# A change to a kernel

A Trainium2 kernel in Tile. Each change is traced through the code before it is run; then its result is given, and at the end why.

## The inputs

From the reference program:

~~~python
D_MODEL = 1024
BATCH = 1
SEQ = 256
DEPTH = 2
GRID_W = 64
CTX_LEN = 256
EPS = 1e-6
N_MOD = 9
D_FF = 2816
CONV_A_W = 256
CONV_A_K = 3
SGU_W = 256
SGU_GROUPS = 4
SGU_GROUP_W = SGU_W // SGU_GROUPS
CHUNK = 128
DA_HEADS = 4
DA_HEAD_DIM = 64
DA_W = DA_HEADS * 2 * DA_HEAD_DIM
ROPE_BASE = 10000.0
ROPE_NF = DA_HEAD_DIM // 4
Q_BLOCK = 128
CONF_W = 256
CONF_K = 31
N_BRANCH = 4
A_OFF = 0
B_OFF = A_OFF + 3 * CONV_A_W
Q_OFF = B_OFF + 2 * SGU_W
K_OFF = Q_OFF + DA_W
V_OFF = K_OFF + DA_W
D_OFF = V_OFF + DA_W
G_OFF = D_OFF + 2 * CONF_W
IN_COLS = G_OFF + N_BRANCH * D_MODEL
kernel_name = "hybrid_gated_mixers_dit_block"
_drawn_inputs = setup_inputs
def setup_inputs(seed: int = 0) -> dict:
    key = jax.random.key(seed)
    ks = iter(jax.random.split(key, 32))
    def nrm(shape, scale):
        return scale * jax.random.normal(next(ks), shape, jnp.float32)
    L, D = DEPTH, D_MODEL
    return {
        "x": nrm((BATCH, SEQ, D), 1.0),
        "c": nrm((BATCH, D), 1.0),
        "ctx": nrm((BATCH, CTX_LEN, D), 1.0),
        "c_ctx": nrm((D,), 1.0),
        "w_ada": nrm((L, D, N_MOD * D), 0.5 * D ** -0.5),
        "b_ada": nrm((L, N_MOD * D), 0.02),
        "norm_g": 1.0 + nrm((L, 3, D), 0.02),
        "ffn1_w1": nrm((L, D, D_FF), D ** -0.5),
        "ffn1_w3": nrm((L, D, D_FF), D ** -0.5),
        "ffn1_w2": nrm((L, D_FF, D), D_FF ** -0.5),
        "ffn2_w1": nrm((L, D, D_FF), D ** -0.5),
        "ffn2_w3": nrm((L, D, D_FF), D ** -0.5),
        "ffn2_w2": nrm((L, D_FF, D), D_FF ** -0.5),
        "w_in": nrm((L, D, IN_COLS), D ** -0.5),
        "conv_a_w": nrm((L, CONV_A_K, CONV_A_W), CONV_A_K ** -0.5),
        "w_a_out": nrm((L, CONV_A_W, D), CONV_A_W ** -0.5),
        "sgu_w": nrm((L, SGU_GROUPS, CHUNK, CHUNK), CHUNK ** -0.5),
        "sgu_b": nrm((L, SGU_GROUPS, CHUNK), 0.02),
        "w_b_out": nrm((L, SGU_W, D), SGU_W ** -0.5),
        "lam_p": nrm((L, 4, DA_HEAD_DIM), 0.1),
        "subln_g": 1.0 + nrm((L, 2 * DA_HEAD_DIM), 0.02),
        "w_c_out": nrm((L, DA_W, D), DA_W ** -0.5),
        "conf_dw": nrm((L, CONF_K, CONF_W), CONF_K ** -0.5),
        "conf_db": nrm((L, CONF_W), 0.02),
        "conf_ln_g": 1.0 + nrm((L, CONF_W), 0.02),
        "conf_ln_b": nrm((L, CONF_W), 0.02),
        "w_d_out": nrm((L, CONF_W, D), CONF_W ** -0.5),
        "w_o": nrm((L, D, D), D ** -0.5),
        "final_g": 1.0 + nrm((D,), 0.02),
    }
def setup_inputs(seed=0):
    import zlib
    import numpy as np
    out = dict(_drawn_inputs(seed))
    spreads = {}
    factors = {'norm_g': 4.042,
     'sgu_b': 41.232,
     'lam_p': 8.0,
     'subln_g': 64.0,
     'conf_db': 55.934,
     'conf_ln_g': 64.0,
     'conf_ln_b': 64.0,
     'final_g': 7.633}
    for name, (base, spread) in spreads.items():
        noise = np.random.default_rng([zlib.crc32(name.encode()), seed]).standard_normal(out[name].shape)
        drawn = base * np.exp(spread * noise) if base else spread * noise
        out[name] = jnp.asarray(drawn.astype(out[name].dtype))
    for name, factor in factors.items():
        out[name] = (out[name] * factor).astype(out[name].dtype)
    return out
~~~

## The kernel

This version passes the check below.

~~~python
import itertools
from contextlib import ExitStack
import numpy as np
import concourse.bass as bass
import concourse.tile as tile
from concourse import mybir
from concourse._compat import with_exitstack
from concourse.masks import make_identity
F32 = mybir.dt.float32
F32R = mybir.dt.float32r
BF16 = mybir.dt.bfloat16
I32 = mybir.dt.int32
AF = mybir.ActivationFunctionType
ALU = mybir.AluOpType
PSUM = bass.MemoryType.PSUM
P = 128
D = 1024
KD = D // P
SEQ = 256
T = 2 * SEQ
DEPTH = 2
D_FF = 2816
KF = D_FF // P
CW = 256
CONF_K = 31
PAD = CONF_K // 2
HEADS = 4
EPS = 1e-6
NRAW, NW, NA = 6, 3, 36
NMM, NT2 = 3, 5
AHEAD, KEEP_LATE, ADA_LATE = 33, 200, 100
BACK, FRONT = 4, 3
JOIN = 2
HK = 3
DLAG = 2
LOADS = 2
ADA_FROM = 3
CONV = {1: 10, 2: 12}
SUBS = ((0, 8), (8, 16), (16, 22))
GC = float(np.sqrt(2.0 / np.pi))
LAM_INIT = [0.8 - 0.6 * float(np.exp(-0.3 * l)) for l in range(DEPTH)]
X_ = slice(0, SEQ)
C_ = slice(SEQ, T)
ALL = slice(0, T)
def f32(ap):
    return ap.bitcast(F32)
@with_exitstack
def backbone(ctx: ExitStack, tc: tile.TileContext, a: dict, out: bass.AP):
    nc = tc.nc
    pin = [False]
    class Engine:
        def __init__(self, e):
            self.e = e
        def __getattr__(self, name):
            f = getattr(self.e, name)
            if not pin[0]:
                return f
            def g(*x, **y):
                return tc.keep_in_program_order(f(*x, **y))
            return g
    V, S, G, PE, SP = (Engine(e) for e in (nc.vector, nc.scalar, nc.gpsimd, nc.tensor, nc.sync))
    cst = ctx.enter_context(tc.tile_pool(name="cst", bufs=1))
    act = ctx.enter_context(tc.tile_pool(name="act", bufs=1))
    wts = ctx.enter_context(tc.tile_pool(name="wts", bufs=1))
    tmp = ctx.enter_context(tc.tile_pool(name="tmp", bufs=1))
    sml = ctx.enter_context(tc.tile_pool(name="sml", bufs=1))
    psm = ctx.enter_context(tc.tile_pool(name="psm", bufs=NMM, space=PSUM))
    psx = ctx.enter_context(tc.tile_pool(name="psx", bufs=7 - NMM, space=PSUM))
    pst = ctx.enter_context(tc.tile_pool(name="pst", bufs=1, space=PSUM))
    n_ = [0]
    def nm(s):
        n_[0] += 1
        return f"{s}_{n_[0]}"
    def T2(dt=F32, tag="t2", bufs=NT2):
        return tmp.tile([P, T] if dt is not BF16 else [P, 2, T], dt, tag=tag, bufs=bufs, name=nm(tag))
    def A2(dt=F32R):
        return act.tile([P, T], dt, tag="a2", bufs=NA, name=nm("a2"))
    def HL(n):
        if 2 * n > T:
            return A2(), A2()
        t = A2()
        return t[:, :n], t[:, n:2 * n]
    def small(shape, dt=F32, tag="s", bufs=4):
        return sml.tile(shape, dt, tag=tag, bufs=bufs, name=nm(tag))
    def pmm():
        return psm.tile([P, T], F32, tag="mm", name=nm("mm"))
    def pax():
        return psx.tile([P, T], F32, tag="ax", name=nm("ax"))
    def pstat():
        return pst.tile([P, T], F32, tag="st", name=nm("st"))
    mhalf = cst.tile([P, 4], F32, name="mhalf")
    G.memset(mhalf, -0.5)
    s32 = cst.tile([P, KD, 32], F32, name="s32")
    G.memset(s32, 0.0)
    ident = cst.tile([P, P], F32, name="ident")
    make_identity(nc, ident)
    ones = cst.tile([P, 1], F32, name="ones")
    G.memset(ones, 1.0)
    cs = cst.tile([P, KD, 2], F32, name="cs")
    SP.dma_start(cs, a["cs"])
    X = [act.tile([P, T], F32, tag="X", bufs=KD, name=f"X{k}") for k in range(KD)]
    for k in range(KD):
        SP.dma_start(X[k], a["xT"][k])
    def cload(name, shape):
        t = cst.tile(shape, F32, name=f"c_{name}")
        G.dma_start(t, a[name])
        return t
    b_ada = cload("b_ada", [P, DEPTH, 72, 2])
    norm_g = cload("norm_g", [P, DEPTH, 3, KD, 2])
    final_g = cload("final_g", [P, KD])
    rope = cload("rope", [P, 2, SEQ])
    conv_a = cload("conv_a", [P, DEPTH, 2, 3])
    conf_dw = cload("conf_dw", [P, DEPTH, 2, CONF_K])
    conf_v = cload("conf_v", [P, DEPTH, 3, 2])
    subln = cload("subln", [P, DEPTH])
    th = small([P, KD, 2], tag="sc")
    S.activation(th, cs, AF.Tanh, scale=0.5)
    V.tensor_scalar(th, th, 0.5, 0.5, ALU.mult, ALU.add)
    V.tensor_tensor(s32[:, :, 0:2], th, cs, ALU.mult)
    s_b = cst.tile([P, 2, D], F32, name="s_b")
    def silu_b():
        SP.dma_start(s_b, a["cs_b"])
        for s in range(2):
            for o in range(0, D, T):
                th = T2()
                S.activation(th, s_b[:, s, o:o + T], AF.Tanh, scale=0.5)
                V.tensor_scalar(th, th, 0.5, 0.5, ALU.mult, ALU.add)
                V.tensor_tensor(s_b[:, s, o:o + T], th, s_b[:, s, o:o + T], ALU.mult)
    nlam = cst.tile([P, DEPTH], F32, name="nlam")
    sg = cst.tile([P, DEPTH], F32, name="sg")
    def constants():
        pin[0] = True
        lam_p = T2().rearrange("p (l i d) -> p l i d", l=DEPTH, i=4)
        G.dma_start(lam_p, a["lam_p"])
        lt = T2()[:, :DEPTH * 128].rearrange("p (l i d) -> p l i d", l=DEPTH, i=2)
        V.tensor_tensor(lt, lam_p[:, :, 0::2, :], lam_p[:, :, 1::2, :], ALU.mult)
        ls = small([P, DEPTH, 2], tag="ls", bufs=1)
        V.tensor_reduce(ls, lt, mybir.AxisListType.X, ALU.add)
        S.activation(ls, ls, AF.Exp)
        V.tensor_tensor(nlam, ls[:, :, 1], ls[:, :, 0], ALU.subtract)
        for l in range(DEPTH):
            V.tensor_scalar(nlam[:, l:l + 1], nlam[:, l:l + 1], -LAM_INIT[l], None, ALU.add)
            V.tensor_scalar(sg[:, l:l + 1], subln[:, l:l + 1], 1 - LAM_INIT[l], None, ALU.mult)
        pin[0] = False
    mods = [cst.tile([P, 72, 2], F32, name=f"mod{l}") for l in range(DEPTH)]
    nrm_a = [[cst.tile([P, KD, 2], F32, name=f"na{l}{i}") for i in range(3)] for l in range(DEPTH)]
    nrm_b = lambda l, i: mods[l][:, 3 * i * KD:(3 * i + 1) * KD, :]
    gate = [[cst.tile([P, KD, 2], F32, name=f"gt{l}{i}") for i in range(3)] for l in range(DEPTH)]
    def raw_load(src, n, ahead=AHEAD):
        r = wts.tile([P, 1024], F32, tag="raw", bufs=NRAW, name=nm("raw"))
        with tc.high_priority(offset=ahead):
            SP.dma_start(r[:, :n], src)
        return r
    class Weights(list):
        wide = 1024
    def split_to(hi, lo, r, o, n, prio=AHEAD, eng=None):
        with tc.high_priority(offset=prio):
            S.copy(hi[:, :n], r[:, o:o + n])
            step = T if eng is None else SEQ
            for q in range(0, n, step):
                e = min(n, q + step)
                (eng or V).tensor_tensor(lo[:, q:e], r[:, o + q:o + e], f32(hi[:, q:e]), ALU.subtract)
        return hi, lo
    def split(r, o, n, eng=None, prio=AHEAD):
        hi = wts.tile([P, 1024], F32R, tag="whi", bufs=NW, name=nm("whi"))
        lo = wts.tile([P, 1024], F32R, tag="wlo", bufs=NW, name=nm("wlo"))
        return Weights([split_to(hi, lo, r, o, n, prio, eng)])
    kept = {}
    def half_tiles(r, prio):
        w = Weights(split_to(A2(), A2(), r, x, T, prio) for x in range(0, 1024, T))
        w.wide = T
        return w
    def keep(key, src, n=2048):
        for o in range(0, n, 1024):
            r = raw_load(src[:, o:o + 1024], 1024)
            kept.setdefault(key, []).append(half_tiles(r, -KEEP_LATE))
    def pair(key, src, pinned=False):
        if key in kept:
            return kept[key]
        rs = [raw_load(src[:, o:o + 1024], 1024) for o in (0, 1024)]
        pin[0] = pinned
        ws = [split(r, 0, 1024) for r in rs]
        pin[0] = False
        return ws
    def mm3(ps, lhs, rhs, start, stop):
        (lh, ll), (rh, rl) = lhs, rhs
        PE.matmul(ps, lh, rh, start=start, stop=False)
        PE.matmul(ps, lh, rl, start=False, stop=False)
        PE.matmul(ps, ll, rh, start=False, stop=stop)
    def wk(w, k, n=P):
        i, o = divmod(k * n, w.wide)
        return tuple(x[:, o:o + n] for x in w[i])
    def cols(t, c):
        return t[0][:, c], t[1][:, c]
    def mods_ready(l, j, k):
        i, what = divmod(j, 3)
        v = mods[l][:, j * KD + k.start:j * KD + k.stop, :]
        if what == 1:
            V.scalar_tensor_tensor(nrm_a[l][i][:, k, :], v, 1.0, norm_g[:, l, i, k, :], ALU.add, ALU.mult)
        elif what == 2:
            V.tensor_scalar(gate[l][i][:, k, :], v, 1.0 if i == 1 else 0.25, None, ALU.mult)
    def ada_steps(l, js):
        for j in js:
            for k in range(KD):
                m = j * KD + k
                r = raw_load(a["w_ada"][l, m // 2][:, m % 2 * D:(m % 2 + 1) * D], D)
                with tc.high_priority(offset=-ADA_LATE):
                    for s in range(2):
                        junk = T2(BF16)
                        V.tensor_tensor_reduce(out=junk.rearrange("p a b -> p (a b)"),
                                               in0=r, in1=s_b[:, s, :], scale=1.0,
                                               scalar=0.0, op0=ALU.mult, op1=ALU.add,
                                               accum_out=mods[l][:, m, s:s + 1])
                yield
            v = mods[l][:, j * KD:(j + 1) * KD, :]
            V.tensor_tensor(v, v, b_ada[:, l, j * KD:(j + 1) * KD, :], ALU.add)
            mods_ready(l, j, slice(0, KD))
    def first_load(k):
        r = [A2(F32) for _ in range(4)]
        for x in range(4):
            SP.dma_start(r[x], a["w_ada0"][k][:, x * T:(x + 1) * T])
        return r, raw_load(a["ffn_a0"][k], 768, 0)
    def ada_first(k, r):
        ps = pax()
        for kk in range(KD):
            j = kk % 4
            PE.matmul(ps[32 * j:32 * j + 32, :256], s32[:, kk, :], r[kk // 2][:, kk % 2 * 256:(kk % 2 + 1) * 256],
                      start=kk < 4, stop=kk >= 4)
        sb = T2()
        S.copy(sb[:, :256], ps[:, :256])
        yield
        pt = pax()
        for b in range(2):
            PE.transpose(pt[:, b * P:(b + 1) * P], sb[:, b * P:(b + 1) * P], ident)
        m = small([P, 2, 2], tag="m0")
        V.tensor_reduce(m, pt[:, :256].rearrange("p (b j x) -> p b x j", b=2, j=4)[:, :, 0:2, :],
                        mybir.AxisListType.X, ALU.add)
        o = mods[0][:, 0:16, :].rearrange("p (j k) s -> p j k s", j=2)[:, :, k, :]
        V.tensor_tensor(o, m, b_ada[:, 0, 0:16, :].rearrange("p (j k) s -> p j k s", j=2)[:, :, k, :], ALU.add)
        mods_ready(0, 1, slice(k, k + 1))
    def rsqrt(v, n):
        y = small([P, n], tag=f"ry{n}")
        G.tensor_tensor(y, v, mhalf[:, :n], ALU.pow)
        return y
    def bcast(ps, col):
        PE.matmul(ps, col.to_broadcast([P, P]), ident, start=True, stop=True)
    sq_acc = {}
    def square_in(m, c):
        key = c.start
        if key not in sq_acc:
            sq_acc[key] = tmp.tile([P, SEQ], F32, tag="ssq", bufs=2, name=nm("ssq"))
            S.activation(sq_acc[key], X[m][:, c], AF.Square)
            return
        sq = T2()
        if m == KD - 1:
            V.tensor_tensor(sq[:, :SEQ], X[m][:, c], X[m][:, c], ALU.mult)
        else:
            S.activation(sq[:, :SEQ], X[m][:, c], AF.Square)
        V.tensor_tensor(sq_acc[key], sq[:, :SEQ], sq_acc[key], ALU.add)
    rms_out = []
    def rms(c, acc=None):
        if acc is None:
            acc = sq_acc.pop(c.start)
        nt = (c.stop - c.start) // P
        ps = pstat()
        for t in range(nt):
            PE.matmul(ps[:, t:t + 1], acc[:, t * P:(t + 1) * P], ones, start=True, stop=True)
        v = small([P, nt], tag="ms")
        V.tensor_scalar(v, ps[:, :nt], 1.0 / D, EPS, ALU.mult, ALU.add)
        y = rsqrt(v, nt)
        yield
        pb = pax()
        for t in range(nt):
            bcast(pb[:, t * P:(t + 1) * P], y[:, t:t + 1])
        rms_out.append(pb[:, :nt * P])
    def modulate(l, i, c, h, rb, k):
        s = c.start // SEQ
        t = T2()
        V.scalar_tensor_tensor(t[:, c], X[k][:, c], nrm_a[l][i][:, k, s:s + 1], rb, ALU.mult, ALU.mult)
        yield
        b = nrm_b(l, i)[:, k, s:s + 1]
        S.activation(h[k][0][:, c], t[:, c], AF.Identity, bias=b)
        V.scalar_tensor_tensor(h[k][1][:, c], t[:, c], b, f32(h[k][0][:, c]), ALU.add, ALU.subtract)
    def modulated(l, i, c, h):
        yield from rms(c)
        rb = rms_out.pop()
        for k in range(KD):
            for _ in modulate(l, i, c, h, rb, k):
                pass
            if k % HK == HK - 1:
                yield
    def h_tiles():
        return [tuple(act.tile([P, T], F32R, tag=f"h{x}", bufs=KD, name=nm("h" + x)) for x in "hl")
                for k in range(KD)]
    def residual(m, ps, l, i, c):
        for s in range(c.start // SEQ, c.stop // SEQ):
            xs = slice(s * SEQ, (s + 1) * SEQ)
            V.scalar_tensor_tensor(X[m][:, xs], ps[:, s * SEQ - c.start:(s + 1) * SEQ - c.start],
                                   gate[l][i][:, m, s:s + 1], X[m][:, xs], ALU.mult, ALU.add)
    def together(ws, h, cc):
        m = cc.stop - cc.start
        qs = [pmm() for _ in ws]
        for k in range(len(h)):
            for q, w in zip(qs, ws):
                mm3(q[:, :m], wk(w, k), cols(h[k], cc), k == 0, k == len(h) - 1)
        return qs
    def halves(c):
        return [slice(o, o + SEQ) for o in range(c.start, c.stop, SEQ)]
    pend = []
    def later(g):
        pend.append(g)
        return g
    def tick():
        for g in list(pend):
            try:
                next(g)
            except StopIteration:
                pend.remove(g)
    def settle(g):
        while g in pend:
            try:
                next(g)
            except StopIteration:
                pend.remove(g)
    def order(ms, c, front=0, back=0):
        if c.stop - c.start == SEQ:
            return [(m, c, True) for m in ms]
        x, y = halves(c)
        f, b = ms[:front], ms[len(ms) - back:]
        def apart(one):
            return [(m, x, True) for m in one] + [(m, y, m != one[-1]) for m in one[::-1]]
        return apart(f) + [(m, c, True) for m in ms[front:len(ms) - back]] + apart(b)
    class Norms:
        def __init__(self, l, i):
            self.l, self.i, self.h, self.g = l, i, None, {}
            self.left = {0: KD, SEQ: KD}
        def add(self, m, c):
            for hh in halves(c):
                square_in(m, hh)
                self.left[hh.start] -= 1
                if not self.left[hh.start]:
                    self.g[hh.start] = later(self.make(hh))
        def make(self, hh):
            self.h = self.h or h_tiles()
            return modulated(self.l, self.i, hh, self.h)
        def need(self, c):
            for hh in halves(c):
                if hh.start in self.g:
                    settle(self.g[hh.start])
            return self.h
    class Final(Norms):
        def __init__(self):
            self.h, self.g, self.left = None, {}, {0: KD}
            self.xg = [A2(F32).rearrange("p (k t) -> p k t", k=2) for _ in range(KD // 2)]
        def make(self, c):
            yield from rms(c)
            rb = rms_out.pop()
            for o in range(0, KD, 2):
                t = T2().rearrange("p (k t) -> p k t", k=2)
                V.tensor_tensor(t, self.xg[o // 2], rb.unsqueeze(1).to_broadcast([P, 2, SEQ]), ALU.mult)
                (SP if o % 4 else S).dma_start(out[:, o:o + 2, :], t)
        def add(self, m, c):
            super().add(m, c)
            S.mul(self.xg[m // 2][:, m % 2, :], X[m][:, c], final_g[:, m:m + 1])
    def swiglu(ps, g, cc):
        m = cc.stop - cc.start
        t = T2()
        S.activation(t[:, :m], ps[0][:, :m], AF.Tanh, scale=0.5)
        u = T2()
        V.scalar_tensor_tensor(u[:, :m], t[:, :m], 1.0, ps[0][:, :m], ALU.add, ALU.mult)
        V.tensor_tensor(u[:, :m], u[:, :m], ps[1][:, :m], ALU.mult)
        S.copy(g[0][:, cc], u[:, :m])
        V.tensor_tensor(g[1][:, cc], u[:, :m], f32(g[0][:, cc]), ALU.subtract)
    def ffn(l, f, src, c, nxt, ada=(), first=None, ahead=()):
        i = 2 * f
        pre = {}
        ada = iter(ada)
        for lo_j, hi_j in SUBS:
            g = {}
            js = list(range(lo_j, hi_j))
            if lo_j == 0 and first is not None:
                g = first()
                js = js[len(g):]
            g.update({j: HL(c.stop - c.start) for j in js})
            for j, cc, fresh in order(js, c, front=FRONT if lo_j == 0 and first is None else 0):
                h = src.need(cc)
                if c == X_ and lo_j == j == 0:
                    pre[2] = pair(None, a["ffn_a"][l, f, 2], True)
                if fresh:
                    w = pre.pop(j) if j in pre else pair(("ffn", j), a["ffn_a"][l, f, j])
                m = cc.stop - cc.start
                if lo_j == 0 and j < 2:
                    ps = together(w, h, cc)
                else:
                    ps = []
                    for y in range(2):
                        ps += together(w[y:y + 1], h, cc)
                        if first is not None or j >= ADA_FROM or lo_j:
                            next(ada, None)
                swiglu(ps, g[j], cc)
                if kept and cc.stop == c.stop and j == (0 if c == ALL else 1):
                    kept.clear()
                tick()
                if hi_j == KF and j >= hi_j - len(ahead):
                    ahead[j - hi_j]()
            nk = hi_j - lo_j
            last = hi_j == KF
            ws = {}
            qs = {}
            for n, (m, cc, fresh) in enumerate(order(list(range(KD)), c, back=BACK if last else 0)):
                for x in (range(JOIN) if n == 0 else (m,) if n >= JOIN and fresh else ()):
                    r = raw_load(a["ffn_b"][l, f, x][:, lo_j * P:hi_j * P], nk * P)
                    ws[x] = split(r, 0, nk * P)
                if n == 0:
                    qs = dict(enumerate(together([ws[x] for x in range(JOIN)], [g[lo_j + k] for k in range(nk)], cc)))
                q = qs.pop(m) if m in qs else together([ws[m]], [g[lo_j + k] for k in range(nk)], cc)[0]
                residual(m, q, l, i, cc)
                if last:
                    nxt.add(m, cc)
                else:
                    next(ada, None)
                tick()
        for _ in ada:
            pass
    def to_hl(src, n=T):
        hi, lo = HL(n)
        S.copy(hi[:, :n], src)
        V.tensor_tensor(lo[:, :n], src, f32(hi[:, :n]), ALU.subtract)
        return hi, lo
    def mix(l, nrm, c, nxt, ahead=()):
        n = c.stop - c.start
        ns = n // SEQ
        nt = n // P
        halves_c = halves(c)
        h = nrm.need(X_)
        W = SEQ + 2 * PAD
        def v3(x):
            return x[:, :n].rearrange("p (s t) -> p s t", t=SEQ)
        def feat(w, cc=c):
            return together([w], nrm.need(cc), cc)[0]
        def half(src, i):
            r = raw_load(src[:, 1024 * i:1024 * (i + 1)], 1024)
            return split(r, 0, 1024)
        cos, sin = rope[:, 0, :], rope[:, 1, :]
        swap = list(range(16, 32)) + list(range(16))
        def rotary(f, ps):
            S.copy(f, ps)
            rot = T2()
            V.stream_shuffle(rot[:, X_], f, swap)
            V.tensor_tensor(rot[:, X_], rot[:, X_], sin, ALU.mult)
            G.tensor_tensor(f, f, cos, ALU.mult)
            V.tensor_tensor(f, rot[:, X_], f, ALU.add)
        class Head:
            rows = (slice(0, 64), slice(64, P))
            def __init__(self, hd):
                self.hd = hd
                self.q = [HL(n) for _ in range(2)]
                for m in range(2):
                    G.memset(f32(self.q[m][1])[self.rows[1 - m], :n], 0.0)
                self.k = (A2(), A2())
                self.of = A2(F32)
            def put_q(self, ps, cc):
                w = cc.stop - cc.start
                src = ps
                if cc.start == 0:
                    f = T2()
                    rotary(f[:, X_], ps[:, X_])
                    self.split_q(f[:, X_], X_)
                    if cc.stop == T:
                        self.split_q(ps[:, C_], C_)
                else:
                    self.split_q(ps[:, :w], cc)
            def split_q(self, f, cc):
                for m in range(2):
                    own, other = self.rows[m], self.rows[1 - m]
                    hi, lo = self.q[m]
                    S.copy(hi[own, cc], f[own])
                    S.copy(hi[other, cc], f[own])
                    V.tensor_tensor(lo[own, cc], f[own], f32(hi[own, cc]), ALU.subtract)
            def put_k(self, ps, cc):
                parts = []
                if cc.start == 0:
                    f = T2()
                    rotary(f[:, X_], ps[:, X_])
                    parts.append((f[:, X_], X_))
                if cc.stop == T:
                    parts.append((ps[:, C_.start - cc.start:C_.stop - cc.start], C_))
                for p, x in parts:
                    for m in range(2):
                        own, other = self.rows[m], self.rows[1 - m]
                        S.copy(self.k[m][own, x], p[own])
                        V.tensor_tensor(self.k[m][other, x], p[own], f32(self.k[m][own, x]), ALU.subtract)
        heads = {}
        def qk_fill(hd):
            src = a["w_qk"][l, hd]
            w = pair(None, src)
            heads[hd] = H = Head(hd)
            H.put_q(feat(w[0]), c)
            yield
            H.put_k(feat(w[1], ALL), ALL)
            yield
        vv = [(A2(), A2()) for _ in range(4)]
        def values(cc):
            nrm.need(cc)
            ts = range(cc.start // P, cc.stop // P)
            pv = {t: pmm() for t in ts}
            for b in range(2):
                for s, w in enumerate(pair(("v", b), a["w_v"][l][:, 2048 * b:2048 * (b + 1)])):
                    for k2 in range(2):
                        k = 4 * b + 2 * s + k2
                        for t in ts:
                            mm3(pv[t], cols(h[k], slice(t * P, (t + 1) * P)), wk(w, k2, 512), k == 0, k == KD - 1)
                tick()
            for t in ts:
                S.copy(vv[t][0], pv[t])
                V.tensor_tensor(vv[t][1], pv[t], f32(vv[t][0]), ALU.subtract)
        def begin():
            heads[0] = H = Head(0)
            w = pair("qk", a["w_qk"][l, 0])
            q, k = together(w, nrm.need(X_), X_)
            H.put_q(q, X_)
            H.put_k(k, X_)
            tick()
            values(X_)
            w = pair("qk", a["w_qk"][l, 0])
            qk = together(w[-ns:], nrm.need(C_), C_)
            H.put_k(qk.pop(), C_)
            if qk:
                H.put_q(qk.pop(), C_)
            tick()
            values(C_)
            kept.clear()
        on = [None] * HEADS
        def unit(H, s, qt, at, es):
            qs, ks = (X_, ALL) if s == 0 else (C_, C_)
            nk = ks.stop - ks.start
            nkt = nk // P
            q0 = qs.start + qt * P
            sums = small([P, 2], tag="sums")
            nb = small([P, 2], tag="nb")
            sc = []
            for m in range(2):
                ps = pax()
                for j, q in enumerate(H.q[m]):
                    PE.matmul(ps[:, :nk], q[:, q0:q0 + P], H.k[m][:, ks], start=j == 0, stop=j == 1)
                V.tensor_reduce(nb[:, m:m + 1], ps[:, :nk], mybir.AxisListType.X, ALU.max)
                sc.append(ps)
            V.tensor_scalar(nb, nb, -0.125, None, ALU.mult)
            pr = []
            for m in range(2):
                p = T2()
                S.activation(p[:, :nk], sc[m][:, :nk], AF.Exp, bias=nb[:, m:m + 1], scale=0.125,
                             accum_out=sums[:, m:m + 1])
                pr.append(p)
            rc = small([P, 1], tag="rc")
            V.reciprocal(rc, sums[:, 1:2])
            V.tensor_scalar(rc, rc, nlam[:, l:l + 1], sums[:, 0:1], ALU.mult, ALU.mult)
            V.scalar_tensor_tensor(pr[1][:, :nk], pr[1][:, :nk], rc, pr[0][:, :nk], ALU.mult, ALU.add)
            V.tensor_scalar(es[:, qt:qt + 1], sums[:, 0:1], sums[:, 0:1], EPS, ALU.mult, ALU.mult)
            yield
            pt = pax()
            for t in range(nkt):
                PE.transpose(pt[:, t * P:(t + 1) * P], pr[1][:, t * P:(t + 1) * P], ident)
            for t2 in range(nkt // 2):
                src = pt[:, t2 * 256:t2 * 256 + 256].rearrange("p (t q) -> p t q", q=P)
                dst = [x.rearrange("p (t q) -> p t q", q=SEQ)[:, :, qt * P:(qt + 1) * P] for x in at[t2]]
                S.copy(dst[0], src)
                V.tensor_tensor(dst[1], src, f32(dst[0]), ALU.subtract)
            if qt == 0:
                return
            yield
            po = pax()[:, :SEQ]
            for t in range(nkt):
                va = cols(vv[ks.start // P + t], slice(H.hd * P, (H.hd + 1) * P))
                mm3(po, va, cols(at[t // 2], slice((t % 2) * SEQ, (t % 2 + 1) * SEQ)), t == 0, t == nkt - 1)
            sq = T2()
            S.activation(H.of[:, qs], po, AF.Identity, scale=sg[:, l:l + 1])
            S.activation(sq[:, X_], po, AF.Square)
            yield
            ps = pstat()
            for t in range(2):
                PE.matmul(ps[:, t:t + 1], sq[:, t * P:(t + 1) * P], ones, start=True, stop=True)
            v = small([P, 2], tag="ms")
            V.scalar_tensor_tensor(v, ps[:, :2], 1.0 / P, es, ALU.mult, ALU.add)
            y = rsqrt(v, 2)
            yield
            pb = pstat()
            for t in range(2):
                bcast(pb[:, t * P:(t + 1) * P], y[:, t:t + 1])
            V.tensor_tensor(H.of[:, qs], pb[:, :SEQ], H.of[:, qs], ALU.mult)
            if s == 0:
                on[H.hd] = HL(n)
            hi, lo = on[H.hd]
            S.copy(hi[:, qs], H.of[:, qs])
            V.tensor_tensor(lo[:, qs], H.of[:, qs], f32(hi[:, qs]), ALU.subtract)
        def gelu2(dst, ps, m):
            s1 = T2()
            S.activation(s1[:, :m], ps, AF.Square)
            V.scalar_tensor_tensor(s1[:, :m], s1[:, :m], 1 / 0.044715, ps, ALU.add, ALU.mult)
            S.activation(s1[:, :m], s1[:, :m], AF.Tanh, scale=0.044715 * GC)
            V.scalar_tensor_tensor(dst, s1[:, :m], 1.0, ps, ALU.add, ALU.mult)
        def ln_stats(z, mv, t2):
            for t in range(2):
                st = small([P, 6], tag="bn")
                V.bn_stats(st, z[:, t * 256:(t + 1) * 256])
                V.bn_aggr(mv[:, 2 * t2 + t, :], st)
        def ln_apply(zs, mv, eps):
            vr = small([P, nt], tag="ms")
            V.tensor_scalar(vr, mv[:, :, 1], eps, None, ALU.add)
            rs = rsqrt(vr, nt)
            for t in range(nt):
                zz = zs[t // 2][:, (t % 2) * 256:(t % 2 + 1) * 256]
                V.tensor_scalar(zz, zz, mv[:, t, 0:1], rs[:, t:t + 1], ALU.subtract, ALU.mult)
        vn, u2, yb = [], [], []
        ws_ = []
        def v_fill():
            r = raw_load(a["sgu_wT"][l], 512)
            ws_.append(Weights([split_to(A2(), A2(), r, 0, 512)]))
            w = pair(None, a["w_bv"][l])
            mv = small([P, nt, 2], tag="mv", bufs=2)
            zv = []
            for t2 in range(nt // 2):
                q = pmm()
                for t in range(2):
                    for k in range(KD):
                        tt = c.start + (2 * t2 + t) * P
                        mm3(q[:, t * 256:(t + 1) * 256], cols(h[k], slice(tt, tt + P)),
                            wk(w[k // 4], k % 4, 256), k == 0, k == KD - 1)
                z = A2(F32)
                gelu2(z, q, T)
                ln_stats(z, mv, t2)
                zv.append(z)
                yield
            ln_apply(zv, mv, 4 * EPS)
            vn.extend(to_hl(z) for z in zv)
        def u_fill():
            w = pair(None, a["w_bu"][l])
            for ct in range(2):
                q = feat(w[ct])
                u2.append(A2(F32))
                gelu2(u2[ct][:, :n], q[:, :n], n)
                yield
        def spatial():
            ws = ws_[0]
            sb = small([P, 2, P], tag="sgub", bufs=1)
            S.dma_start(sb, a["sgu_b"][l])
            for ct in range(2):
                sf = T2()
                for t2 in range(nt // 2):
                    ps = pax()
                    for t in range(2):
                        mm3(ps[:, t * 256:(t + 1) * 256],
                            cols(vn[t2], slice(t * 256 + ct * P, t * 256 + (ct + 1) * P)),
                            wk(ws, ct, 256), True, True)
                    for g in range(2):
                        rows = slice(64 * g, 64 * g + 64)
                        src = ps[rows].rearrange("p (t x) -> p t x", t=2)[:, :, g * P:(g + 1) * P]
                        dst = sf[rows, t2 * 256:(t2 + 1) * 256].rearrange("p (t x) -> p t x", t=2)
                        V.tensor_tensor(dst, src, sb[rows, ct:ct + 1, :].to_broadcast([64, 2, P]), ALU.add)
                V.scalar_tensor_tensor(sf[:, :n], sf[:, :n], 0.5, u2[ct][:, :n], ALU.mult, ALU.mult)
                yb.append(to_hl(sf[:, :n], n))
                yield
        dwh = small([P, 2, CONF_K], tag="dwh", bufs=1)
        pin[0] = True
        V.tensor_scalar(dwh, conf_dw[:, l], 0.5, None, ALU.mult)
        gb = small([P, 2, 2], tag="gb", bufs=1)
        V.tensor_scalar(gb, conf_v[:, l, 1:3, :], 0.5, None, ALU.mult)
        pin[0] = False
        accs, yd = [], []
        def padded():
            pd = tmp.tile([P, 2, W], F32, tag="pad", bufs=2, name=nm("pad"))
            G.memset(pd, 0.0)
            return pd
        def d_fill():
            for ct in range(2):
                w = pair(None, a["w_d"][l, ct])
                pa = feat(w[0])
                yield
                pb = feat(w[1])
                t = T2()
                S.activation(t[:, :n], pb[:, :n], AF.Tanh, scale=0.5)
                pd = padded()
                V.scalar_tensor_tensor(pd[:, :ns, PAD:PAD + SEQ], v3(t), 1.0, v3(pa), ALU.add, ALU.mult)
                accs.append(A2(F32))
                taps.append(taps_of(pd, v3(accs[ct]), ct))
                yield
        taps, done = [], []
        def taps_of(pd, acc, ct):
            for j in range(CONF_K):
                src = pd[:, :ns, j:j + SEQ]
                if j == 0:
                    V.tensor_scalar(acc, src, dwh[:, ct, 0:1], conf_v[:, l, 0, ct:ct + 1], ALU.mult, ALU.add)
                else:
                    V.scalar_tensor_tensor(acc, src, dwh[:, ct, j:j + 1], acc, ALU.mult, ALU.add)
                yield
        def convolve(m):
            for _ in range(m):
                while taps and next(taps[0], taps) is taps:
                    taps.pop(0)
        def conf_norm():
            mv = small([P, nt, 2], tag="mv", bufs=2)
            zts = []
            for t2 in range(nt // 2):
                pt = pax()
                for t in range(2):
                    for ct in range(2):
                        tt = 2 * t2 + t
                        PE.transpose(pt[:, t * 256 + ct * P:t * 256 + (ct + 1) * P],
                                     accs[ct][:, tt * P:(tt + 1) * P], ident)
                z = A2(F32)
                S.copy(z, pt)
                ln_stats(z, mv, t2)
                zts.append(z)
            ln_apply(zts, mv, EPS)
            yield
            for ct in range(2):
                pt = pax()
                for tt in range(nt):
                    PE.transpose(pt[:, tt * P:(tt + 1) * P],
                                 zts[tt // 2][:, (tt % 2) * 256 + ct * P:(tt % 2) * 256 + (ct + 1) * P], ident)
                t = T2()
                S.activation(t[:, :n], pt[:, :n], AF.Tanh, bias=gb[:, 1, ct:ct + 1], scale=gb[:, 0, ct:ct + 1])
                y = T2()
                S.activation(y[:, :n], pt[:, :n], AF.Identity, bias=gb[:, 1, ct:ct + 1], scale=gb[:, 0, ct:ct + 1])
                V.scalar_tensor_tensor(y[:, :n], t[:, :n], 1.0, y[:, :n], ALU.add, ALU.mult)
                yd.append(to_hl(y[:, :n], n))
                yield
        ya = []
        def a_fill():
            for ct in range(2):
                w = pair(None, a["w_a"][l, ct])
                pc = feat(w[0])
                cg = T2()
                S.copy(cg[:, :n], pc[:, :n])
                yield
                px = feat(w[1])
                pd = padded()
                V.tensor_tensor(pd[:, :ns, 1:1 + SEQ], v3(cg), v3(px), ALU.mult)
                acc = A2(F32)
                av = v3(acc)
                V.tensor_scalar(av, pd[:, :ns, 0:SEQ], conv_a[:, l, ct, 0:1], None, ALU.mult)
                for j in (1, 2):
                    V.scalar_tensor_tensor(av, pd[:, :ns, j:j + SEQ], conv_a[:, l, ct, j:j + 1], av,
                                           ALU.mult, ALU.add)
                yield
                pg = feat(half(a["w_a"][l, 2], ct))
                V.tensor_tensor(acc[:, :n], acc[:, :n], pg[:, :n], ALU.mult)
                ya.append(to_hl(acc[:, :n], n))
                yield
        begin()
        others = itertools.chain(v_fill(), u_fill(), a_fill())
        per = 1 if ns == 2 else 2
        for hd in range(HEADS):
            H = heads[hd]
            fill = qk_fill(hd + 1) if hd < HEADS - 1 else iter(())
            for s in range(ns):
                at = [(A2(), A2()) for _ in range(2 if s == 0 else 1)]
                es = small([P, 2], tag="es", bufs=6)
                for qt in range(2):
                    later(unit(H, s, qt, at, es))
                    tick()
                    for _ in range(per):
                        if next(fill, fill) is fill:
                            next(others, None)
        for _ in others:
            tick()
        later(spatial())
        for _ in d_fill():
            tick()
        def gate_of(w):
            q = feat(w)
            t = A2(F32)
            S.activation(t[:, :n], q[:, :n], AF.Tanh, scale=0.5)
            tick()
            return t
        def gated(w, kk, ys, t, tot):
            q = pax()
            for k, y in enumerate(ys):
                mm3(q[:, :n], wk(w, kk + k), cols(y, slice(0, n)), k == 0, k == len(ys) - 1)
            V.scalar_tensor_tensor(t[:, :n], t[:, :n], 1.0, q[:, :n], ALU.add, ALU.mult)
            if tot is not None:
                V.tensor_tensor(t[:, :n], t[:, :n], tot[:, :n], ALU.add)
            return t
        tots = []
        for m in range(KD):
            w = pair(None, a["w_g"][l, m][:, 0:2048])
            ts = [gate_of(w[0]), gate_of(w[1])]
            convolve(CONV[ns])
            ts.append(gate_of(half(a["w_g"][l, m], 2)))
            if m == 0:
                while len(pend):
                    tick()
            w = half(a["w_out"][l, m], 0)
            tot = None
            for b, ys in enumerate((ya, yb, on)):
                tot = gated(w, 2 * b, ys, ts[b], tot)
            tots.append(tot)
            if not taps and not done:
                done.append(later(conf_norm()))
        convolve(2 * CONF_K)
        if not done:
            done.append(later(conf_norm()))
        merged = []
        ts = []
        ahead = list(ahead)
        dos = []
        for m in range(KD + DLAG):
            if ns == 1 and m in (1, 3):
                dos.append(half_tiles(raw_load(a["w_do"][l, len(dos)], 1024), AHEAD))
            if m < KD:
                ts.append(gate_of(half(a["w_g"][l, m], 3)))
            if m == DLAG - 1:
                settle(done[0])
            m -= DLAG
            if m < 0:
                continue
            if ns == 2 and m % 4 == 0:
                w = split(raw_load(a["w_do"][l, m // 4], 1024), 0, 1024)
            elif ns == 1:
                w = dos[m // 4]
            tot = gated(w, 2 * (m % 4), yd, ts[m], tots[m])
            hi, lo = HL(n)
            S.activation(hi[:, :n], tot[:, :n], AF.Copy, scale=0.5)
            V.scalar_tensor_tensor(lo[:, :n], tot[:, :n], 0.5, f32(hi[:, :n]), ALU.mult, ALU.subtract)
            merged.append((hi, lo))
            if m % 4 == 3 and ahead:
                ahead.pop(0)()
        ws = {}
        for n, (m, cc, fresh) in enumerate(order(list(range(KD)), c, back=BACK)):
            lc = slice(cc.start - c.start, cc.stop - c.start)
            for x in (range(JOIN) if n == 0 else (m,) if n >= JOIN and fresh else ()):
                ws[x] = split(raw_load(a["w_o"][l, x], 1024), 0, 1024)
            if n == 0:
                qs = dict(enumerate(together([ws[x] for x in range(JOIN)], merged, lc)))
            q = qs.pop(m) if m in qs else together([ws[m]], merged, lc)[0]
            residual(m, q, l, 1, cc)
            nxt.add(m, cc)
            tick()
    n0 = Norms(0, 0)
    n0.h = h_tiles()
    def first():
        pin[0] = True
        loads = [first_load(k) for k in range(LOADS)]
        acc = A2(F32)
        S.activation(acc, X[0], AF.Square)
        for k in range(1, KD):
            sq = A2(F32)
            S.activation(sq, X[k], AF.Square)
            V.tensor_tensor(acc, sq, acc, ALU.add)
        norm = rms(ALL, acc)
        next(norm)
        ada = ada_first(0, loads[0][0])
        next(ada)
        next(ada, None)
        for _ in norm:
            pass
        rb = rms_out.pop()
        ps = [pmm() for _ in range(3)] + [pax() for _ in range(2)] + [pstat()]
        def ready(k):
            parts = [modulate(0, 0, c, n0.h, rb[:, c], k) for c in (X_, C_)]
            for g in parts:
                next(g)
            w = split(loads[k][1], 0, 768, G)
            for g in parts:
                next(g, None)
            return w
        w = ready(0)
        for k in range(KD):
            if k + LOADS < KD:
                loads.append(first_load(k + LOADS))
            steps = [lambda j=j: mm3(ps[j], wk(w, j), n0.h[k], k == 0, k == KD - 1) for j in range(6)]
            if k < KD - 1:
                ada = ada_first(k + 1, loads[k + 1][0])
                steps.insert(0, lambda: next(ada))
                steps.insert(2 if k else 3, lambda: next(ada, None))
            for f in steps:
                f()
            if k < KD - 1:
                w = ready(k + 1)
        pin[0] = False
        g = {j: (A2(), A2()) for j in range(3)}
        for j in range(3):
            swiglu(ps[2 * j:2 * j + 2], g[j], ALL)
        silu_b()
        constants()
        return g
    def for_ffn(l, f):
        return [lambda j=j: keep(("ffn", j), a["ffn_a"][l, f, j]) for j in range(2)]
    def for_mix(l):
        return [lambda: keep("qk", a["w_qk"][l, 0])] + [
            lambda b=b: keep(("v", b), a["w_v"][l][:, 2048 * b:2048 * (b + 1)]) for b in range(2)]
    n1, n2 = Norms(0, 1), Norms(0, 2)
    ffn(0, 0, n0, ALL, n1, ada_steps(0, range(2, 9)), first, for_mix(0))
    mix(0, n1, ALL, n2, for_ffn(0, 1))
    n3 = Norms(1, 0)
    ffn(0, 1, n2, ALL, n3, ada_steps(1, range(6)), None, for_ffn(1, 0))
    n4 = Norms(1, 1)
    ffn(1, 0, n3, ALL, n4, ada_steps(1, range(6, 9)), None, for_mix(1))
    n5 = Norms(1, 2)
    mix(1, n4, X_, n5, for_ffn(1, 1))
    fin = Final()
    ffn(1, 1, n5, X_, fin)
    fin.need(X_)
def _layout(i):
    f = lambda x: np.ascontiguousarray(x, dtype=np.float32)
    L = DEPTH
    g = {}
    cat = np.concatenate([i["x"][0], i["ctx"][0]], axis=0)
    g["xT"] = f(cat.T.reshape(KD, P, T))
    g["cs"] = f(np.stack([i["c"][0], i["c_ctx"]], -1).reshape(KD, P, 2).transpose(1, 0, 2))
    def kp(w, n):
        *b, K, M = w.shape
        w = w.reshape(*b, K // P, P, M // n, n)
        nb = len(b)
        w = np.moveaxis(w, (nb + 2, nb + 1), (nb, nb + 1))
        return w.reshape(*b, M // n, P, K // P * n)
    g["cs_b"] = f(np.broadcast_to(np.stack([i["c"][0], i["c_ctx"]]), (P, 2, D)))
    wa = i["w_ada"].reshape(L, KD, P, 9216)
    g["w_ada0"] = f(wa[0, ..., :2048].reshape(KD, P, 2, KD, P).transpose(3, 1, 0, 2, 4).reshape(KD, P, 2048))
    g["w_ada"] = f(i["w_ada"].transpose(0, 2, 1).reshape(L, 36, 2, P, D).transpose(0, 1, 3, 2, 4).reshape(L, 36, P, 2 * D))
    twice = lambda x: np.repeat(x[..., None], 2, axis=-1)
    g["b_ada"] = f(twice(i["b_ada"].reshape(L, 72, P).transpose(2, 0, 1)))
    g["norm_g"] = f(twice(i["norm_g"].reshape(L, 3, KD, P).transpose(3, 0, 1, 2)))
    g["final_g"] = f(i["final_g"].reshape(KD, P).T)
    g["ffn_a"] = f(np.stack([np.concatenate([kp(i[f"ffn{k}_w1"], P), kp(i[f"ffn{k}_w3"], P)], -1)
                             for k in (1, 2)], 1))
    g["ffn_a0"] = f(np.stack([i["ffn1_w1"][0, :, :384].reshape(KD, P, 3, P),
                              i["ffn1_w3"][0, :, :384].reshape(KD, P, 3, P)], 3).reshape(KD, P, 768))
    g["ffn_b"] = f(np.stack([kp(i[f"ffn{k}_w2"], P) for k in (1, 2)], 1))
    w = i["w_in"]
    t = kp(w, P)
    two = lambda x, y: np.concatenate([t[:, x], t[:, y]], -1)
    g["w_a"] = f(np.stack([two(2, 4), two(3, 5), two(0, 1)], 1))
    g["w_bu"] = f(two(6, 7))
    g["w_bv"] = f(kp(w[..., 1024:1280], 256)[:, 0])
    g["w_qk"] = f(np.stack([two(10 + j, 14 + j) for j in range(HEADS)], 1))
    g["w_v"] = f(kp(w[..., 2304:2816], 512)[:, 0])
    g["w_d"] = f(np.stack([two(22, 24), two(23, 25)], 1))
    g["w_g"] = f(np.concatenate([t[:, 26 + 8 * b:34 + 8 * b] for b in range(4)], -1))
    g["w_out"] = f(np.concatenate([kp(i[n], P) for n in ("w_a_out", "w_b_out", "w_c_out")], -1))
    d = kp(i["w_d_out"], P)
    g["w_do"] = f(np.concatenate([d[:, x::4] for x in range(4)], -1))
    g["w_o"] = f(kp(i["w_o"], P))
    g["sgu_wT"] = f(i["sgu_w"].transpose(0, 3, 1, 2).reshape(L, P, 512))
    g["sgu_b"] = f(np.repeat(i["sgu_b"].reshape(L, 2, 2, 1, P), 64, axis=3).reshape(L, 2, P, P).transpose(0, 2, 1, 3))
    g["conv_a"] = f(i["conv_a_w"].reshape(L, 3, 2, P).transpose(3, 0, 2, 1))
    g["conf_dw"] = f(i["conf_dw"].reshape(L, CONF_K, 2, P).transpose(3, 0, 2, 1))
    g["conf_v"] = f(np.stack([i["conf_db"], i["conf_ln_g"], i["conf_ln_b"]], 1).reshape(L, 3, 2, P).transpose(3, 0, 1, 2))
    g["subln"] = f(i["subln_g"].T)
    g["lam_p"] = f(np.broadcast_to(i["lam_p"], (P, L, 4, 64)))
    tok = np.arange(SEQ)
    inv = (10000.0 ** (-np.arange(16, dtype=np.float32) / np.float32(16))).astype(np.float32)
    d = np.arange(P) % 64
    pos = np.where((d // 32 == 0)[:, None], (tok // 64)[None], (tok % 64)[None]).astype(np.float32)
    ang = (pos * inv[d % 16][:, None]).astype(np.float32)
    sign = np.where((d % 32) // 16 == 0, -1.0, 1.0).astype(np.float32)[:, None]
    g["rope"] = f(np.stack([np.cos(ang), np.sin(ang) * sign], 1))
    return g
def kernel(**inputs):
    import concourse.bacc as bacc
    from concourse.bass_utils import run_bass_kernel_spmd
    nc = bacc.Bacc("TRN2", target_bir_lowering=False, num_devices=1)
    arrays = _layout({k: np.asarray(v) for k, v in inputs.items()})
    aps = {k: nc.dram_tensor(f"in_{k}", v.shape, F32, kind="ExternalInput").ap() for k, v in arrays.items()}
    out = nc.dram_tensor("out_xT", (P, KD, SEQ), F32, kind="ExternalOutput").ap()
    with tile.TileContext(nc) as tc:
        backbone(tc, aps, out)
    r = run_bass_kernel_spmd(nc, [{f"in_{k}": v for k, v in arrays.items()}], core_ids=[0])
    o = r.results[0]["out_xT"].reshape(P, KD, SEQ)
    return np.ascontiguousarray(o.transpose(2, 1, 0)).reshape(1, SEQ, D)
~~~

## The check

Each version is built for the chip and then run in the instruction-level simulator with its race detector on. The run must end, and the outputs must be finite and agree with the reference within bounds. A version can fail by a data race, a semaphore race, a deadlock, NaN or inf, wrong values, a read of memory that it has not written, or a refusal by the build. The simulator fills memory that was never written with NaN and refuses most reads of bytes that still belong to an earlier tile. Tile gives a tile its slot at its first write; tiles of one tag take their slots in the order in which the code first writes them, while other ready work may be reordered; a deadlock over slots is found when the kernel is built.

## Change 1, to the kernel above

~~~diff
--- before.py
+++ after.py
@@ -33,7 +33,7 @@
 JOIN = 2
 HK = 3
 DLAG = 2
-LOADS = 2
+LOADS = 3
 ADA_FROM = 3
 CONV = {1: 10, 2: 12}
 SUBS = ((0, 8), (8, 16), (16, 22))
@@ -98,15 +98,20 @@
     G.memset(ones, 1.0)
     cs = cst.tile([P, KD, 2], F32, name="cs")
     SP.dma_start(cs, a["cs"])
-    X = [act.tile([P, T], F32, tag="X", bufs=KD, name=f"X{k}") for k in range(KD)]
-    for k in range(KD):
-        SP.dma_start(X[k], a["xT"][k])
-    def cload(name, shape):
+    X2 = [act.tile([P, 2, T], F32, tag="X", bufs=KD // 2, name=f"X{k}") for k in range(KD // 2)]
+    for k in range(KD // 2):
+        SP.dma_start(X2[k], a["xT"][:, 2 * k:2 * k + 2, :])
+    X = [X2[k // 2][:, k % 2, :] for k in range(KD)]
+    late = []
+    def cload(name, shape, now=False):
         t = cst.tile(shape, F32, name=f"c_{name}")
-        G.dma_start(t, a[name])
+        if now:
+            G.dma_start(t, a[name])
+        else:
+            late.append((t, a[name]))
         return t
-    b_ada = cload("b_ada", [P, DEPTH, 72, 2])
-    norm_g = cload("norm_g", [P, DEPTH, 3, KD, 2])
+    b_ada = cload("b_ada", [P, DEPTH, 72, 2], True)
+    norm_g = cload("norm_g", [P, DEPTH, 3, KD, 2], True)
     final_g = cload("final_g", [P, KD])
     rope = cload("rope", [P, 2, SEQ])
     conv_a = cload("conv_a", [P, DEPTH, 2, 3])
@@ -118,14 +123,18 @@
     V.tensor_scalar(th, th, 0.5, 0.5, ALU.mult, ALU.add)
     V.tensor_tensor(s32[:, :, 0:2], th, cs, ALU.mult)
     s_b = cst.tile([P, 2, D], F32, name="s_b")
+    def late_loads():
+        SP.dma_start(s_b, a["cs_b"])
+        for t, src in late + list(zip(sgu_b, (a["sgu_b"][l] for l in range(DEPTH)))):
+            SP.dma_start(t, src)
     def silu_b():
-        SP.dma_start(s_b, a["cs_b"])
         for s in range(2):
             for o in range(0, D, T):
                 th = T2()
                 S.activation(th, s_b[:, s, o:o + T], AF.Tanh, scale=0.5)
                 V.tensor_scalar(th, th, 0.5, 0.5, ALU.mult, ALU.add)
                 V.tensor_tensor(s_b[:, s, o:o + T], th, s_b[:, s, o:o + T], ALU.mult)
+    sgu_b = [cst.tile([P, 2, P], F32, name=f"sgub{l}") for l in range(DEPTH)]
     nlam = cst.tile([P, DEPTH], F32, name="nlam")
     sg = cst.tile([P, DEPTH], F32, name="sg")
     def constants():
@@ -642,8 +651,7 @@
                 yield
         def spatial():
             ws = ws_[0]
-            sb = small([P, 2, P], tag="sgub", bufs=1)
-            S.dma_start(sb, a["sgu_b"][l])
+            sb = sgu_b[l]
             for ct in range(2):
                 sf = T2()
                 for t2 in range(nt // 2):
@@ -843,21 +851,28 @@
         loads = [first_load(k) for k in range(LOADS)]
         acc = A2(F32)
         S.activation(acc, X[0], AF.Square)
-        for k in range(1, KD):
+        for k in range(1, KD - 2):
             sq = A2(F32)
             S.activation(sq, X[k], AF.Square)
             V.tensor_tensor(acc, sq, acc, ALU.add)
-        norm = rms(ALL, acc)
-        next(norm)
+        norms = []
+        for c in (X_, C_):
+            for k in range(KD - 2, KD):
+                sq = A2(F32)
+                S.activation(sq[:, c], X[k][:, c], AF.Square)
+                V.tensor_tensor(acc[:, c], sq[:, c], acc[:, c], ALU.add)
+            norms.append(rms(c, acc[:, c]))
+            next(norms[-1])
         ada = ada_first(0, loads[0][0])
         next(ada)
+        rb = []
+        for g in norms:
+            next(g, None)
+            rb.append(rms_out.pop())
         next(ada, None)
-        for _ in norm:
-            pass
-        rb = rms_out.pop()
         ps = [pmm() for _ in range(3)] + [pax() for _ in range(2)] + [pstat()]
         def ready(k):
-            parts = [modulate(0, 0, c, n0.h, rb[:, c], k) for c in (X_, C_)]
+            parts = [modulate(0, 0, c, n0.h, rb[c.start // SEQ], k) for c in (X_, C_)]
             for g in parts:
                 next(g)
             w = split(loads[k][1], 0, 768, G)
@@ -868,6 +883,8 @@
         for k in range(KD):
             if k + LOADS < KD:
                 loads.append(first_load(k + LOADS))
+            elif k + LOADS == KD:
+                late_loads()
             steps = [lambda j=j: mm3(ps[j], wk(w, j), n0.h[k], k == 0, k == KD - 1) for j in range(6)]
             if k < KD - 1:
                 ada = ada_first(k + 1, loads[k + 1][0])
@@ -906,7 +923,7 @@
     L = DEPTH
     g = {}
     cat = np.concatenate([i["x"][0], i["ctx"][0]], axis=0)
-    g["xT"] = f(cat.T.reshape(KD, P, T))
+    g["xT"] = f(cat.T.reshape(KD, P, T).transpose(1, 0, 2))
     g["cs"] = f(np.stack([i["c"][0], i["c_ctx"]], -1).reshape(KD, P, 2).transpose(1, 0, 2))
     def kp(w, n):
         *b, K, M = w.shape
~~~

### Trace

1. The diff, in its order.
 - `LOADS` goes 2 → 3: three `first_load` groups (tags `a2`, `raw`) are issued up front.
 - `X` becomes four `[P, 2, T]` tiles, and `X[k]` is a view of `X2[k // 2]`; each load reads `a["xT"][:, 2k:2k+2, :]`.
 - `cload` defers all but `b_ada` and `norm_g` into `late`.
 - `late_loads` puts `s_b`, the deferred constants and `sgu_b` on SP. `silu_b` loses its DMA.
 - `sgu_b` becomes two `cst` tiles; the `sgub` tag in `sml` goes, with its DMA.
 - `first`: squares for chunks 6 and 7 are split per half, with two `rms` generators (`st`, `ms`, `ry2`, `ax`) instead of one, and `rb` is a list of two.
 - `late_loads` is called at `k + LOADS == KD`.
 - `_layout` transposes `xT`.

2. `X` layout. `cat.T.reshape(KD, P, T).transpose(1, 0, 2)` has shape (128, 8, 512), so `[:, 2k:2k+2, :]` is (128, 2, 512) and matches `X2[k]`. `X[5]` is `X2[2][:, 1, :]`, holding features 640..767, the same bytes as the old `xT[5]`. Partitions come from dim 0 on the SBUF side. Four tiles of 4096 B equal eight of 2048 B. This closes.

3. Deferred constants: who writes before the first read? `late_loads` runs in `first` at k = 5 (5 + 3 = 8). `constants()` reads `subln` and `silu_b()` reads `s_b` after the loop. `conf_dw`, `conf_v`, `rope`, `conv_a` and `sgu_b` are read in `mix`, and `final_g` in `Final`, later still. Inside the loop `mods_ready` reads `norm_g` and `ada_first` reads `b_ada`, both loaded at once with `True`. `late_loads` looks up `sgu_b` at call time, after its definition. In traced order every write precedes its read, and Tile derives the semaphores from that.

4. Space. The `cst` pool before the change, padded to 32 B: 32 + 1024 + 512 + 32 + 64 + 1152 + 384 + 32 + 2048 + 64 + 512 + 64 + 32 + 8192 + 32 + 32 + 1152 + 384 + 384 = 16128 B.
 `act`: 16384 + 73728 + 32768 = 122880. `wts`: 24576 + 24576 = 49152. `tmp`: 10240 + 2048 + 4608 = 16896. `sml`: about 2880 with `sgub`.
 The sum is 207936 B. The change adds 2048 and removes 1024, giving 208960 B. The Trainium skill (SBUF) puts usable space near 208 KiB, 212992 B, so about 4032 B remain. No space refusal is seen.

5. `a2` slots. Up front: 3 × 4 load tiles, `acc`, five `sq` for k = 1..5, and 2 × 2 half `sq`, which is 22 tiles of 36. The loop adds four each at k = 0..4. Load 6 at k = 3 would bring the running total to 38, but the `sq` tiles, `acc` and the four tiles of load 0 have had their last reads by then. `raw` holds at most about four of six. This gives no cycle by itself.

6. The new square code. `rms(c, acc[:, c])` has nt = 2, so `acc[:, t * P:...]` covers the 256-column view. `sq[:, c]` is written and read over the same columns. Each generator runs to its `yield` with the first `next`; the second `next(g, None)` allocates `pb`, broadcasts and appends to `rms_out`, and the pop follows at once. `rb[c.start // SEQ]` picks index 0 or 1, each `[P, 256]`, matching `X[k][:, c]`. Values are right.

7. The `st` bank. The first `rms` writes `ps`, and `V.tensor_scalar(v, ps[:, :nt], ...)` is its last read; the second `rms` then takes the single slot, and its own read frees it for `ps[5] = pstat()`. Nothing later is needed to release either. This closes.

8. The `ax` banks. `psx` has `bufs=7 - NMM` = 4, and each `pax()` is `[P, T]` F32, 2 KiB, one bank. Who holds them in `first`?
 First writes in code order: `ada_first(0)` `ps`; `pb` of the X half; `pb` of the C half; `pt` of `ada_first(0)`. That is four tiles. `S.copy(sb[:, :256], ps[:, :256])` frees the first, and the `tensor_reduce` into `m` frees `pt`. The two `pb` tiles remain, because `ready(k)` reads `rb[0]` and `rb[1]` for every k through 7.
 Previously one `rms(ALL, acc)` made one `pb` of 512 columns, hence one bank.

9. The loop at k = 0. `steps` after the inserts is: `next(ada)`, mm 0, mm 1, `next(ada, None)`, mm 2, mm 3, mm 4, mm 5. `ada_first(1)` takes a third bank for `ps` and a fourth (or the freed third) for `pt`; both are freed after their copy and reduce. Then `mm3(ps[3], ...)` and `mm3(ps[4], ...)` make the first writes of the two `pax` accumulators in `ps = [pmm() for _ in range(3)] + [pax() for _ in range(2)] + [pstat()]`. They take the two remaining banks. Held now: `rb[0]`, `rb[1]`, `ps[3]`, `ps[4]`, four of four.

10. Suspicion: does anything free a bank before k = 1 needs one? At k = 1 the first step is `next(ada)` for `ada_first(2)`, whose `ps = pax()` is written by `PE.matmul(ps[32 * j:...])`. It needs a fifth `ax` tile.
 - `ps[3]` and `ps[4]` are released after `swiglu(ps[2 * j:2 * j + 2], ...)`, which follows the loop and needs the k = 7 matmuls.
 - `rb[0]` and `rb[1]` are released after `ready(7)`. `ready(2)` reads `nrm_a[0][0][:, 2, s]`, written by `mods_ready(0, 1, slice(2, 3))`, which needs `ada_first(2)`.
 So `ada_first(2)` waits for a bank whose release depends on `ada_first(2)`. A reordering cannot help: tiles of a tag are first written in code order, `pin[0]` is True here, and the data dependence alone closes the cycle.

11. Check of the count against the old code: one `rb` + `ps[3]` + `ps[4]` = 3, leaving one bank in which `ada_first(k)` uses `ps` and then `pt` in turn. The old count fits four exactly, and the second `rb` bank removes that spare.

12. Remaining places. `spatial` reads `sgu_b[l]` at `sb[rows, ct:ct + 1, :]` with the same shape as before. `late_loads` moves to SP, which may issue plain DMA. Neither adds a fault.

13. Weighing: values, layout and SBUF space close. The PSUM slot cycle at k = 1 of `first` holds on every schedule and should be met while the kernel is being scheduled, before any simulation. The forecast is a deadlock over the `ax` slots found at build.

Verdict before the run: it deadlocks (chance of passing: 3 in 100).

### Result

The version deadlocked.

~~~text
DeadlockException: Deadlock detected!
Tile pad_1135_5332 (needed by I-5333, InstMemset from kernel.py::680) is waiting for a slot of tag 'pad' of pool 'tmp' (bufs=2); all of that tag's slots are held by pad_1038_4906, pad_1098_5139.
Tile ax_83_336 (needed by I-337, InstMatmult from kernel.py::59) is waiting for a slot of tag 'ax' of pool 'psx' (bufs=4); all of that tag's slots are held by ax_51_233, ax_52_236, ax_58_249, ax_59_250.
Tile raw_175_758 (needed by I-759, InstDMACopy from kernel.py::161) is waiting for a slot of tag 'raw' of pool 'wts' (bufs=6); all of that tag's slots are held by raw_108_454, raw_121_514, raw_32_177, raw_69_274, raw_82_334, raw_95_394.
If the tiles on a line above must be live at the same time, raise bufs= for their tag or give some of them another tag.
  line 983, in kernel: with tile.TileContext(nc) as tc:
~~~

## Trying a fix

Steps 8 to 10 found this: the `ax` line's holders `ax_51_233` and `ax_52_236` match the accumulators `ps[3]` and `ps[4]`, `ax_58_249` and `ax_59_250` the two `pb`, and `ax_83_336` the `ps` of `ada_first(2)`. The halves need one shared bank; the `raw` and `pad` waits follow.

~~~diff
--- before.py
+++ after.py
@@ -268,5 +268,5 @@
         V.tensor_tensor(sq_acc[key], sq[:, :SEQ], sq_acc[key], ALU.add)
     rms_out = []
-    def rms(c, acc=None):
+    def rms(c, acc=None, pb=None):
         if acc is None:
             acc = sq_acc.pop(c.start)
@@ -279,5 +279,6 @@
         y = rsqrt(v, nt)
         yield
-        pb = pax()
+        if pb is None:
+            pb = pax()
         for t in range(nt):
             bcast(pb[:, t * P:(t + 1) * P], y[:, t:t + 1])
@@ -857,4 +858,5 @@
             V.tensor_tensor(acc, sq, acc, ALU.add)
         norms = []
+        both = pax()
         for c in (X_, C_):
             for k in range(KD - 2, KD):
@@ -862,5 +864,5 @@
                 S.activation(sq[:, c], X[k][:, c], AF.Square)
                 V.tensor_tensor(acc[:, c], sq[:, c], acc[:, c], ALU.add)
-            norms.append(rms(c, acc[:, c]))
+            norms.append(rms(c, acc[:, c], both[:, c]))
             next(norms[-1])
         ada = ada_first(0, loads[0][0])
~~~

Both halves now broadcast into one 512-column `ax` tile, so `both`, `ps[3]` and `ps[4]` hold three of four banks and `ada_first(k)` has the fourth for `ps`, then `pt`. Each broadcast starts and stops alone on its own columns, so clearing written-bits costs no data. `both` takes its slot only at its first write. SBUF is unchanged; the remaining risk is a fault in the deferred loads or the 42 `a2` tiles that the deadlock hid. Chance of passing: 88 in 100.

The patched version passed the check.

The run confirms that one shared `ax` tile ends the deadlock and that the 42 `a2` tiles and deferred loads pass the check; it was not run on a chip. The patch cures the fault. X-half reads of `both` now wait for the C-half broadcast too, since Tile orders accesses to one bank. The cause swaps the holders: "`ax_51_233` and `ax_52_236` match the accumulators" is false; by `nm` order they are the two `pb`, and `ax_58_249` and `ax_59_250` are `ps[3]` and `ps[4]`.

## Why change 1 failed

A tag's slot returns only after the last use of the tile that holds it, as the code and the message show. If every slot of the tag is held by a tile whose last use needs a result that itself waits for a slot of the tag, the wait cannot end, and since the tag's tiles are first written in code order, reordering other work does not help. Before the change one 512-column broadcast served both halves, so one `ax` slot stayed free for `ada_first` on each trip.

On a chip. The build stops while the instructions are being ordered, so no program exists and nothing reaches a chip.

The trace in hindsight. The forecast was right, and by the real cause. Step 10 decided it, on the counts of steps 8 and 9; step 11 correctly explains why four slots sufficed before.

Step 5 is false where it says "`raw` holds at most about four of six": the message lists six held, and the names place them as loads 2 to 7. Its conclusion that this gives no cycle by itself survives. Step 10 goes too far with "the data dependence alone closes the cycle": no data puts the first writes of `ps[3]` and `ps[4]` ahead of `ada_first(2)`; the code order of the tag's first writes does, as the same sentence also says.

The patched version shows that the layout, the late loads, the `sgu_b` move and `LOADS = 3` together are acceptable to the check.

To carry over. When a change adds a tile of a tag, in SBUF or PSUM, that lives through a loop, recount the tag's long-lived slots and confirm that each later trip still finds a free one, especially if the trip's output is needed to release the others.
